# A change to a kernel

A Trainium2 kernel in Tile. Each change is traced through the code before it is run; then its result is given, and at the end why.

## The inputs

From the reference program:

~~~python
D_MODEL = 1024
BATCH = 1
SEQ = 256
DEPTH = 2
CHUNK = 64
Q_BLOCK = 128
ROPE_THETA = 10000.0
RMS_EPS = 1e-6
D_FF = 2816
DA_HEADS = 4
DA_HEAD_DIM = 64
DA_V_DIM = 2 * DA_HEAD_DIM
DA_WIDTH = DA_HEADS * DA_V_DIM
ML_HEADS = 4
ML_QK_DIM = 64
ML_V_DIM = 128
ML_WIDTH = ML_HEADS * ML_V_DIM
ML_CONV = 4
ML_QK_COLS = 2 * ML_HEADS * ML_QK_DIM
MIX_WIDTH = DA_WIDTH + ML_WIDTH
COLS = (DA_HEADS * 2 * DA_HEAD_DIM, DA_HEADS * 2 * DA_HEAD_DIM, DA_WIDTH,
        ML_QK_COLS, ML_WIDTH, ML_WIDTH, 2 * ML_HEADS)
SPLIT_IDX = tuple(int(s) for s in np.cumsum(COLS)[:-1])
IN_COLS = int(sum(COLS))
kernel_name = 'hybrid_diffattn_mlstm_macaron'
_drawn_inputs = setup_inputs
def setup_inputs(seed: int = 0) -> dict:
    key = jax.random.key(seed)
    ks = jax.random.split(key, 13)
    f32 = jnp.float32
    x = jax.random.normal(ks[0], (BATCH, SEQ, D_MODEL), f32)
    ffn_w_in = jax.random.normal(ks[1], (DEPTH, 2, D_MODEL, 2 * D_FF), f32) * D_MODEL ** -0.5
    ffn_w_out = jax.random.normal(ks[2], (DEPTH, 2, D_FF, D_MODEL), f32) * D_FF ** -0.5
    norm_gains = 1.0 + 0.05 * jax.random.normal(ks[3], (DEPTH, 6, D_MODEL), f32)
    mix_w_in = jax.random.normal(ks[4], (DEPTH, D_MODEL, IN_COLS), f32) * D_MODEL ** -0.5
    mix_w_out = jax.random.normal(ks[5], (DEPTH, MIX_WIDTH, D_MODEL), f32) * MIX_WIDTH ** -0.5
    da_lambda = 0.1 * jax.random.normal(ks[6], (DEPTH, 4, DA_HEAD_DIM), f32)
    da_subln_g = 1.0 + 0.05 * jax.random.normal(ks[7], (DEPTH, DA_V_DIM), f32)
    ml_conv_w = jax.random.normal(ks[8], (DEPTH, ML_CONV, ML_QK_COLS), f32) * ML_CONV ** -0.5
    ml_conv_b = 0.01 * jax.random.normal(ks[9], (DEPTH, ML_QK_COLS), f32)
    ml_gate_b = jnp.concatenate([
        0.1 * jax.random.normal(ks[10], (DEPTH, ML_HEADS), f32),
        jax.random.uniform(ks[11], (DEPTH, ML_HEADS), f32, minval=3.0, maxval=6.0)], axis=-1)
    ml_norm_g = 1.0 + 0.05 * jax.random.normal(ks[12], (DEPTH, ML_V_DIM), f32)
    return {'x': x, 'ffn_w_in': ffn_w_in, 'ffn_w_out': ffn_w_out, 'norm_gains': norm_gains,
            'mix_w_in': mix_w_in, 'mix_w_out': mix_w_out, 'da_lambda': da_lambda,
            'da_subln_g': da_subln_g, 'ml_conv_w': ml_conv_w, 'ml_conv_b': ml_conv_b,
            'ml_gate_b': ml_gate_b, 'ml_norm_g': ml_norm_g}
def setup_inputs(seed=0):
    import zlib
    import numpy as np
    out = dict(_drawn_inputs(seed))
    spreads = {}
    factors = {'ml_conv_b': 7.249}
    for name, (base, spread) in spreads.items():
        noise = np.random.default_rng([zlib.crc32(name.encode()), seed]).standard_normal(out[name].shape)
        drawn = base * np.exp(spread * noise) if base else spread * noise
        out[name] = __import__('jax').numpy.asarray(drawn.astype(out[name].dtype))
    for name, factor in factors.items():
        out[name] = (out[name] * factor).astype(out[name].dtype)
    return out
~~~

## The kernel

This version passes the check below. Parts that the changes do not touch are left out, as marked.

~~~python
import contextlib
import math
import numpy as np
import concourse.bass as bass
from concourse import mybir
F32 = mybir.dt.float32
F32R = mybir.dt.float32r
AF = mybir.ActivationFunctionType
ALU = mybir.AluOpType
AX = mybir.AxisListType
PSUM = bass.MemoryType.PSUM
P = 128
D = 1024
S = 256
NT = S // P
L = 2
DFF = 2816
NC_FF = DFF // 256
KT = D // P
CH = P
EPS = 1e-6
BIG = -1.0e30
DEFER = 3
AHEAD = 2
AT = (0, 2, 6, 6, 7, 22, 24, 24, 24, 24, 36, 31, 24, 38, 34, 40, 40, 52, 52, 57, 61, 60, 61, 67, 67, 69, 71, 78, 74, 74, 78, 84)
FIRST = """W5 T000 T001 A000 A001 B000 B001 W1 T002 T003 H00 L00 A002 A003 B002 B003 W1 M000 H01 L01
# ... lines 27 to 29 left out
SCRATCH = 1024
FILL = 896
CFILL = 384
PIECES_FFN = 3 * NC_FF
MIX_GROUPS = (1536, 0, 512, 2048, 1024, 2560)
PIECES_MIX = 2 * len(MIX_GROUPS) + 4
PIECES_LAYER = 2 * PIECES_FFN + PIECES_MIX
C1 = (("wg", (L, KT, 8)), ("rope", (2, NT, 64)), ("convw", (L, 4, 4)), ("convb", (L, 4)),
      ("gda", (L,)), ("gml", (L,)), ("gateb", (L, 8)))
def _lam_init(l):
    return 0.8 - 0.6 * math.exp(-0.3 * l)
def _pack(inp):
# ... lines 42 to 47 left out
    def ffn(at, l, f):
        a = w_in[l, f].reshape(2, 4, P, 2, NC_FF, 256)
        a = a.transpose(4, 0, 2, 1, 3, 5).reshape(NC_FF, 2, P, 2048)
        b = w_out[l, f].reshape(NC_FF, 2, P, D).transpose(0, 2, 1, 3).reshape(NC_FF, P, 2048)
        order = [a[0, 0], a[0, 1]]
        for c in range(1, NC_FF):
            order += [a[c, 0], a[c, 1], b[c - 1]]
        for piece in order + [b[NC_FF - 1]]:
            w[at] = piece
            at += 1
    for l in range(L):
        at = l * PIECES_LAYER
        ffn(at, l, 0)
        at += PIECES_FFN
        for n, lo in enumerate(MIX_GROUPS):
            a = m_in[l][:, lo:lo + 512].reshape(2, 4, P, 512).transpose(0, 2, 1, 3)
            w[at + 2 * n:at + 2 * n + 2] = a.reshape(2, P, 2048)
# ... lines 65 to 78 left out
    inv = (f32(10000.0) ** (-np.arange(0, 64, 2, dtype=f32) / f32(64))).astype(f32)
    ang = np.arange(S, dtype=f32)[:, None] * inv[None, :]
    cos, sin = np.cos(ang).astype(f32), np.sin(ang).astype(f32)
    rope = np.stack([np.concatenate([cos, cos], 1), np.concatenate([-sin, sin], 1)])
    s = np.arange(P)[:, None]
    j = np.arange(P)[None, :]
    mask = np.where((s // CH == j // CH) & (s <= j), 0.0, BIG).astype(f32)
    first = (np.arange(S) % CH == 0)
    scan = np.stack([np.where(first, 0.0, 1.0), np.where(first, BIG, 0.0)]).astype(f32)
    def everywhere(v):
        return np.broadcast_to(np.asarray(v).reshape(1, -1), (P, np.asarray(v).size))
# ... lines 90 to 102 left out
class _Trunk:
    def __init__(self, tc, a, out, pools):
        self.tc, self.nc, self.a, self.out = tc, tc.nc, a, out
        self.const, self.wr, self.wl, self.wh, self.tr, self.k2, self.k4, self.ded, self.hp, self.sm, self.ps = pools
        self.piece_at = 0
        self.n = 0
        self.turns = []
        self.halves = 0
        self.lend = True
    def name(self, s):
        self.n += 1
        return f"{s}_{self.n}"
    TAGS = {"kwn": ("kwn", 2), "aT0": ("aT0", 1), "aT1": ("aT1", 1)}
    for _n in ("nat", "ra", "rb", "rv", "tmp", "y", "so", "xg"):
        TAGS[_n] = ("ev", 5)
    def t2(self, nm, shape=(P, 512), dt=F32):
        tag, bufs = self.TAGS.get(nm, ("k2", 4))
        return self.k2.tile(list(shape), dt, tag=tag, bufs=bufs, name=self.name(nm))
    def t4(self, nm, shape):
        return self.k4.tile(list(shape), F32, tag="k4", name=self.name(nm))
    def small(self, nm, shape, bufs=None):
        return self.sm.tile(list(shape), F32, tag=nm, name=self.name(nm))
    def junk_tile(self, n=512):
        return self.k2.tile([P, n], mybir.dt.bfloat16, tag="junk", bufs=2, name=self.name("junk"))
    def bank(self, tag, shape=(P, 512)):
        return self.ps.tile(list(shape), F32, tag=tag, name=self.name(tag))
    def bank_pin(self, shape=(P, 512)):
        return self.ps.tile(list(shape), F32, tag="pin", bufs=2, name=self.name("pin"))
    def bank_tr(self, shape=(P, 512)):
        return self.ps.tile(list(shape), F32, tag="ptr", bufs=2, name=self.name("ptr"))
    def bank_bk(self, shape=(P, 512)):
        return self.ps.tile(list(shape), F32, tag="bk", bufs=4, name=self.name("bk"))
    def constants(self):
        t = self.const.tile([P, P + L * 3 * KT], F32, name="c_0")
        self.nc.scalar.dma_start(t, self.a["c0"])
        self.ident, self.gpre = t[:, 0:P], t[:, P:]
    def constants_mix(self):
        nc, a = self.nc, self.a
        c1 = self.const.tile([P, sum(math.prod(v) for _, v in C1)], F32, name="c_1")
        self.after(nc.sync.dma_start(c1, a["c1"]), [self.load])
        at = 0
        for name, shape in C1:
            n = math.prod(shape)
            dims = " ".join("abc"[:len(shape)])
            v = c1[:, at:at + n].rearrange(f"p ({dims}) -> p {dims}", **dict(zip("abc", shape)))
            setattr(self, name, v)
            at += n
        self.scan = self.const.tile([100, 2, S], F32, name="c_scan")
        self.after(nc.sync.dma_start(self.scan.rearrange("p a b -> p (a b)"), a["scan"]), [self.load])
        for l in range(L):
            nc.gpsimd.tensor_scalar(self.gda[:, l:l + 1], self.gda[:, l:l + 1], 1.0 - _lam_init(l), None, op0=ALU.mult)
        nc.gpsimd.tensor_scalar(self.gml, self.gml, 0.5, None, op0=ALU.mult)
        self.wgc = self.const.tile([P, L, KT, 16], F32R, name="c_wgc")
        ia = nc.scalar.activation(self.wgc[:, :, :, 0:8], self.wg, AF.Copy)
        iv = nc.vector.tensor_tensor(self.wgc[:, :, :, 8:16], self.wg, self.wgc[:, :, :, 0:8].bitcast(F32), op=ALU.subtract)
        self.fold = self.const.tile([16, 8], F32, name="c_fold")
        self.after(nc.vector.tensor_tensor(self.fold, self.ident[0:16, 0:8], self.ident[0:16, 8:16], op=ALU.add), [iv])
        mraw = self.t2("mraw", (P, P))
        self.after(nc.sync.dma_start(mraw, a["mask"]), [self.load])
        self.mask = self.const.tile([P, P], F32R, name="c_mask")
        self.identr = self.const.tile([P, P], F32R, name="c_identr")
        nc.scalar.activation(self.mask, mraw, AF.Copy)
        self.after(nc.scalar.activation(self.identr, self.ident, AF.Copy), [ia])
        lamv = self.t2("lamv", (P, L, 4, 64))
        self.after(nc.sync.dma_start(lamv.rearrange("p l a b -> p l (a b)"), a["lam"].partition_broadcast(P)), [self.load])
        prod = self.t2("lamp", (P, L, 2, 64))
        nc.vector.tensor_tensor(prod, lamv[:, :, 0::2, :], lamv[:, :, 1::2, :], op=ALU.mult)
        sums = self.const.tile([P, L, 2], F32, name="c_lams")
        nc.vector.tensor_reduce(sums, prod, axis=AX.X, op=ALU.add)
        self.lamsum = sums
        self.neglam = self.const.tile([P, L], F32, name="c_neglam")
        self.g2 = self.ded.tile([P, NT, 2, 4, 32], F32, name="g2")
        nc.gpsimd.memset(self.g2, 0.0)
        self.hot = self.const.tile([100, 4], F32, name="c_hot")
        ih = nc.vector.tensor_reduce(self.hot, self.ident[0:100].rearrange("p (a b) -> p b a", a=4)[:, 0:4, :], axis=AX.X,
                                     op=ALU.add)
        self.after(ih, [iv])
        self.ul = self.ded.tile([100, S], F32R, name="ul")
        nc.gpsimd.memset(self.ul.bitcast(F32), 0.0)
        for p in (64, 96):
            nc.gpsimd.memset(self.ul[p:p + 4].bitcast(F32), 1.0)
        self.md = self.ded.tile([100, NT, 4, P], F32R, name="md")
        nc.gpsimd.memset(self.md.bitcast(F32), 0.0)
        for t in range(NT):
            i = nc.scalar.activation(self.md[0:36, t], self.hot[0:36].unsqueeze(2).broadcast_to([36, 4, P]), AF.Copy)
            self.after(i, [ia])
        self.hotp = self.const.tile([36, 2, P], F32R, name="c_hotp")
        self.after(nc.vector.tensor_copy(self.hotp.rearrange("p a (b d) -> p (a b) d", b=2),
                                         self.hot[0:36].unsqueeze(2).broadcast_to([36, 4, 64])), [iv])
        self.qk = self.ded.tile([P, 4, S], F32, name="qk")
        self.qd = self.ded.tile([P, 2, CH], F32, name="qd")
        self.vx = self.ded.tile([P, NT, 4, P + 1], F32, name="vx")
        self.wt = self.ded.tile([P, NT, 2, 2, P], F32, name="wt")
        nc.gpsimd.memset(self.vx, 1.0)
        self.xpad = self.ded.tile([P, 4, S + 3], F32, name="xpad")
        nc.gpsimd.memset(self.xpad[:, :, 0:3], 0.0)
    def after(self, ins, others):
        for o in others:
            self.tc.add_manual_dep(ins.ins, o.ins.name, mybir.DependencyInfo(
                mybir.DependencyClass.NoSync, mybir.DependencyReason.DATA), reason="turn")
    def table(self, name, last=None):
        self.loaded = self.nc.scalar.preload_act_table_set(name)
        self.after(self.loaded, self.users + ([last] if last else []))
        self.users = []
    def func(self, *args, **kw):
        i = self.nc.scalar.activation(*args, **kw)
        self.after(i, [self.loaded])
        self.users.append(i)
        return i
    def piece(self):
        parts = self.begin_piece()
        return [parts(), parts()]
    def begin_piece(self):
        nc, i = self.nc, self.piece_at
        self.piece_at += 1
        raw = self.raw_tile(i)
        self.load = nc.sync.dma_start(raw.rearrange("p a b -> p (a b)"), self.a["w"][i])
        js = iter(range(2))
        def part():
            j = next(js)
            lo, hi = self.half_tiles(i, j)
            ia = nc.scalar.activation(hi, raw[:, j], AF.Copy)
            iv = nc.vector.tensor_tensor(lo, raw[:, j], hi.bitcast(F32), op=ALU.subtract)
            for oa, ov in self.turns.pop(0) if self.turns else ():
                self.after(ia, [oa] if oa else [])
                self.after(iv, [ov] if ov else [])
            return hi, lo
        return part
    def half_tiles(self, i, j):
        pools = (self.k4, "k4", self.k4, "k4") if self.lend and self.halves % 10 in (2, 5, 8) else (self.wl, "wl", self.wh, "wh")
        self.halves += 1
        return [pools[n].tile([P, 1024], F32R, tag=pools[n + 1], name=f"{nm}_{i}_{j}") for n, nm in ((0, "wl"), (2, "wh"))]
    def raw_tile(self, i):
        return self.wr.tile([P, 2, 1024], F32, tag="wr", name=f"wr_{i}")
    def start(self):
        nc, a = self.nc, self.a
        sp, act = nc.sync, nc.scalar
        def load_x(q, t, hf, c=slice(0, 512)):
            q.dma_start(self.x[t][:, hf * 512 + c.start:hf * 512 + c.stop], a["x"][t, hf][:, c])
        def load_w(q, i, k, n=1):
            if k == 0:
                self.early[i] = self.raw_tile(i)
            q.dma_start(self.early[i].rearrange("p a b -> p (a b)")[:, k * 512:(k + n) * 512].rearrange("p (k c) -> p k c", k=n),
                        a["w"][i].rearrange("a b -> (a b)").rearrange("(k p c) -> p k c", k=4, p=P)[:, k:k + n])
        self.constants()
        load_x(sp, 0, 0, slice(0, 256))
        load_x(sp, 0, 0, slice(256, 512))
        load_w(act, 0, 0)
        load_w(sp, 0, 1)
# ... lines 252 to 260 left out
    def first_chunk(self, pins, xT):
        nc = self.nc
        ptr, th, tl, hi, lo = {}, {}, {}, {}, {}
        def T(t, hf, k):
            if k % 2 == 0:
                bank = (self.bank_pin if hf else self.bank_bk)((P, 4, P)) if k else self.bank_tr((P, 4, P))
                for j in range(k, k + 2):
                    ptr[t, hf, j] = bank[:, j, :]
            if k == 0:
                th[t, hf] = self.tr.tile([P, 4, P], F32R, tag="th", name=self.name("th"))
                tl[t, hf] = self.tr.tile([P, 4, P], F32R, tag="tl", name=self.name("tl"))
                xT[t].append((th[t, hf], tl[t, hf]))
            at = (4 * hf + k) * P
            nc.tensor.transpose(ptr[t, hf, k], self.x[t][:, at:at + P], self.ident)
        def gain(hf, k):
            return self.gpre[:, 4 * hf + k:4 * hf + k + 1]
        def A(t, hf, k):
            nc.scalar.activation(th[t, hf][:, k], ptr[t, hf, k], AF.Copy, scale=gain(hf, k))
        def B(t, hf, k):
            nc.vector.scalar_tensor_tensor(tl[t, hf][:, k], ptr[t, hf, k], gain(hf, k), th[t, hf][:, k].bitcast(F32),
                                           op0=ALU.mult, op1=ALU.subtract)
        def raw(i, k):
            return self.early[i].rearrange("p a b -> p (a b)")[:, k * 512:(k + 1) * 512]
        def H(i, k):
            if k % 2 == 0:
                lo[i, k // 2], hi[i, k // 2] = self.half_tiles(i, k // 2)
            self.cast = nc.scalar.activation(self.cols({k // 2: (hi[i, k // 2], lo[i, k // 2])}, k)[0], raw(i, k), AF.Copy)
        def L(i, k):
            wh, wl = self.cols({k // 2: (hi[i, k // 2], lo[i, k // 2])}, k)
            self.split = nc.vector.tensor_tensor(wl, raw(i, k), wh.bitcast(F32), op=ALU.subtract)
        def M(t, i, k):
            wh, wl = self.cols({k // 2: (hi[i, k // 2], lo[i, k // 2])}, k)
            xh, xl = th[t, i][:, k], tl[t, i][:, k]
            start, stop = (i, k) == (0, 0), (i, k) == (1, 3)
            nc.tensor.matmul(pins[t], xh, wh, start=start, stop=False)
            nc.tensor.matmul(pins[t], xl, wh, start=False, stop=False)
            nc.tensor.matmul(pins[t], xh, wl, start=False, stop=stop)
        ops = dict(T=T, A=A, B=B, H=H, L=L, M=M, W=self.warm)
        for step in FIRST.split():
            ops[step[0]](*(int(c) for c in step[1:]))
    def warm(self, n):
        bank = self.bank_bk()
        for _ in range(n):
            self.nc.tensor.matmul(bank, self.zero[:, 0:P], self.zero, start=True, stop=True)
    @staticmethod
    def cols(piece, k):
        c = slice((k % 2) * 512, (k % 2) * 512 + 512)
        hi, lo = piece[k // 2]
        return hi[:, c], lo[:, c]
    def mm3(self, ps, xh, xl, wh, wl, start, stop):
        mm = self.nc.tensor.matmul
        mm(ps, xh, wh, start=start, stop=False)
        mm(ps, xh, wl, start=False, stop=False)
        mm(ps, xl, wh, start=False, stop=stop)
    def rsqrt(self, ss, width=1):
        r = self.small(f"rs{width}", (P, width))
        self.nc.gpsimd.tensor_tensor(r, ss, self.half[:, :width], op=ALU.pow)
        return r
    def prenorm(self, t, gi):
        return [self.prenorm_half(t, gi, hf) for hf in range(2)]
    def prenorm_half(self, t, gi, hf):
        nc, x = self.nc, self.x[t]
        ptr = self.bank_tr((P, 4, P))
        for k in range(4):
            nc.tensor.transpose(ptr[:, k, :], x[:, (4 * hf + k) * P:(4 * hf + k + 1) * P], self.ident)
        xg = self.t2("xg", (P, 4, P))
        th = self.tr.tile([P, 4, P], F32R, tag="th", name=self.name("th"))
        tl = self.tr.tile([P, 4, P], F32R, tag="tl", name=self.name("tl"))
# ... lines 329 to 331 left out
        iv = nc.vector.tensor_tensor(tl, xg, th.bitcast(F32), op=ALU.subtract)
        self.last = (ia, iv)
        return th, tl
    def square(self, t, hf, ss):
        return self.nc.scalar.activation(self.junk_tile(), self.x[t][:, hf * 512:hf * 512 + 512], AF.Square,
                                         scale=1.0 / 32, accum_out=ss[:, hf:hf + 1])
    def rstd(self, t):
        ss = self.small("ss", (P, 2))
        for hf in range(2):
            self.square(t, hf, ss)
        return self.rsqrt_sum(ss, EPS)
    def rsqrt_sum(self, ss, eps):
        s1 = self.small("s1", (P, 1))
        self.nc.vector.scalar_tensor_tensor(s1, ss[:, 0:1], eps, ss[:, 1:2], op0=ALU.add, op1=ALU.add)
        return self.rsqrt(s1)
    def load_gpost(self, gi):
        g = self.const.tile([P, D], F32, tag="gpost", bufs=1, name=self.name("gpost"))
        self.after(self.nc.sync.dma_start(g, self.a["gpost"][gi].partition_broadcast(P)), [self.load])
        return g
    def postnorm(self, t, po, g, half, store=False):
        nc, x = self.nc, self.x[t]
        ss = self.small("ssp", (P, 2))
        tmp = [self.t2("tmp") for _ in range(2)]
        def square(hf):
            return nc.scalar.activation(self.junk_tile(), po[hf], AF.Square, scale=1.0 / (16 if half else 32),
                                        accum_out=ss[:, hf:hf + 1])
        def scaled(hf):
            nc.vector.tensor_tensor(tmp[hf], po[hf], g[:, hf * 512:hf * 512 + 512], op=ALU.mult)
        square(0)
        scaled(0)
        ia = square(1)
        r = self.rsqrt_sum(ss, EPS * (4 if half else 1))
        scaled(1)
        for lo, n in ((0, 512), (512, 256), (768, 256)) if store else ((0, 512), (512, 512)):
            c, k = slice(lo, lo + n), slice(lo % 512, lo % 512 + n)
            iv = nc.vector.scalar_tensor_tensor(x[:, c], tmp[lo // 512][:, k], r, x[:, c], op0=ALU.mult, op1=ALU.add)
            if store:
                (nc.scalar if lo == 512 else nc.sync).dma_start(self.out[t][:, c], x[:, c])
        return ia, iv
    def run(self, phases):
        xT, r, last = [], [], []
        def enter(t, ph):
            xT.append(self.prenorm(t, ph))
            last.append(self.last)
        region = contextlib.ExitStack()
        post = []
        for ph in range(phases):
            half = ph % 3 != 1
            now = (xT, r)
            seen = 0
            self.turns = [[], [], [], [], last[:1], post] if ph else []
            for step in (self.ffn if half else self.mixer)(now, ph):
                if step == "second":
                    enter(1, ph)
                    r.append(self.rstd(1))
                    self.turns = [last[1:]] * 6
                elif step == "running":
                    region.close()
                elif step == "middle":
                    if ph == 0:
                        self.constants_mix()
                elif step == "ending":
                    region.enter_context(self.tc.manual_schedule(engines={mybir.EngineType.PE}))
                elif step == "next":
                    if ph + 1 < phases:
                        xT, r, last = [], [], []
                        enter(0, ph + 1)
                else:
                    post = [self.postnorm(seen, step[1], step[2], half, ph + 1 == phases)]
                    seen += 1
                    if seen == NT and ph + 1 < phases:
                        r.append(self.rstd(0))
        region.close()
    def ffn_hidden(self, pin, r):
        nc = self.nc
        sil = self.t2("sil", (P, 256))
        self.func(sil, pin[:, 0:256], AF.Silu, scale=r)
        h = self.t2("h", (P, 256))
        nc.vector.scalar_tensor_tensor(h, pin[:, 256:512], r, sil, op0=ALU.mult, op1=ALU.mult)
        return h
    def ffn_split(self, h):
        nc = self.nc
        ptr = self.bank_tr((P, 2, P))
        for k in range(2):
            nc.tensor.transpose(ptr[:, k, :], h[:, k * P:(k + 1) * P], self.ident)
        hh = self.hp.tile([P, 2, P], F32R, tag="hh", name=self.name("hh"))
        hl = self.hp.tile([P, 2, P], F32R, tag="hl", name=self.name("hl"))
        nc.scalar.activation(hh, ptr, AF.Copy)
        nc.vector.tensor_tensor(hl, ptr, hh.bitcast(F32), op=ALU.subtract)
        return hh, hl
    def ffn_evac(self, pin, r):
        return self.ffn_split(self.ffn_hidden(pin, r))
    def ffn(self, pre, gi_post):
        xT, r = pre
        def in_piece(t, kh, pin, w):
            xh, xl = xT[t][kh]
            for k in range(4):
                self.mm3(pin, xh[:, k, :], xl[:, k, :], *self.cols(w, k),
                         start=kh == 0 and k == 0, stop=kh == 1 and k == 3)
        def out_part(c, t, h, wo):
            hh, hl = h[t]
            for hf in range(2):
                for k in range(2):
                    self.mm3(po[t][hf], hh[:, k, :], hl[:, k, :], *self.cols(wo, 2 * k + hf),
                             start=c == 0 and k == 0, stop=c == NC_FF - 1 and k == 1)
        po, pend = None, []
        if not xT:
            xT += [[], []]
            pins = [self.bank_bk() for _ in range(NT)]
            self.piece_at = 2
            with self.tc.manual_schedule(engines={mybir.EngineType.PE, mybir.EngineType.Activation, mybir.EngineType.DVE}):
                self.first_chunk(pins, xT)
            self.turns = [[(self.cast, self.split)]]
            for t in range(NT):
                ss = self.small("ss", (P, 2))
                for hf in range(2):
                    self.after(self.square(t, hf, ss), [self.cast])
                r.append(self.rsqrt_sum(ss, EPS))
            h = [self.ffn_evac(pins[t], r[t]) for t in range(NT)]
            begin = 1
        else:
            w0 = [self.piece(), self.piece()]
            w1 = [self.piece()]
            pa, pa1 = self.bank_pin(), self.bank_pin()
            in_piece(0, 0, pa, w0[0])
            in_piece(0, 1, pa, w0[1])
            ha = self.ffn_hidden(pa, r[0])
            yield "second"
            in_piece(0, 0, pa1, w1[0])
            ha = self.ffn_split(ha)
            pb = self.bank_pin()
            in_piece(1, 0, pb, w0[0])
            in_piece(1, 1, pb, w0[1])
            yield "running"
            w1.append(self.piece())
            in_piece(0, 1, pa1, w1[1])
            hb = self.ffn_evac(pb, r[1])
            pend = [(0, [ha, hb], self.piece())]
            pb1 = self.bank_pin()
            ha1 = self.ffn_evac(pa1, r[0])
            in_piece(1, 0, pb1, w1[0])
            in_piece(1, 1, pb1, w1[1])
            po = [[self.bank_bk() for _ in range(2)] for _ in range(NT)]
            for t in range(NT):
                out_part(0, t, *pend[0][1:])
            pend = []
            h = [ha1, self.ffn_evac(pb1, r[1])]
            begin = 2
        for c in range(begin, NC_FF):
            ws = [self.piece(), self.piece()]
            pend.append((c - 1, h, self.piece()))
            if c == 3:
                g = self.load_gpost(gi_post)
                yield "middle"
            pins = [self.bank_pin() for _ in range(NT)]
            for kh in range(2):
                for t in range(NT):
                    in_piece(t, kh, pins[t], ws[kh])
            if c == NC_FF - 1:
                break
            h = [self.ffn_evac(pins[t], r[t]) for t in range(NT)]
            if len(pend) == DEFER - 1 or po is None:
                if po is None:
                    po = [[self.bank_bk() for _ in range(2)] for _ in range(NT)]
                cc, hc, wo = pend.pop(0)
                for t in range(NT):
                    out_part(cc, t, hc, wo)
        yield "ending"
        h = [self.ffn_evac(pins[0], r[0]), None]
        pend.append((c, h, self.piece()))
        out_part(pend[0][0], 0, *pend[0][1:])
        h[1] = self.ffn_evac(pins[1], r[1])
        for p in pend[1:]:
            out_part(p[0], 0, *p[1:])
        yield "done", po[0], g
        for p in pend[:-1]:
            out_part(p[0], 1, *p[1:])
        yield "next"
        out_part(pend[-1][0], 1, *pend[-1][1:])
        yield "done", po[1], g
    def mixer(self, pre, gi_post):
        m = _Mixer(self, pre, gi_post // 3)
        ws = [self.piece(), self.piece()]
        self.lend = False
        ws1 = [self.piece()]
        pins, pins1 = [self.bank_pin()], [self.bank_pin()]
        m.part(0, 0, pins[0], ws[0])
        m.part(0, 1, pins[0], ws[1])
        m.gate_part(0)
        m.conv_input(0, pins[0])
        yield "second"
        m.part(0, 0, pins1[0], ws1[0])
        m.conv_input_t(0)
        pins.append(self.bank_pin())
        ws1.append(self.piece())
        m.gate_part(1)
        gpost = []
        m.traverse(self, pins[1], ws, pins1, ws1, lambda: gpost.append(self.load_gpost(gi_post)))
        gpost = gpost[0]
        self.lend = True
        ws = [self.piece() for _ in range(4)]
        po = [[self.bank_bk() for _ in range(2)] for _ in range(NT)]
        def outp(t, part, hf):
            for k in range(4):
                yh, yl = m.yT[t][part]
                self.mm3(po[t][hf], yh[:, k, :], yl[:, k, :], *self.cols(ws[2 * part + k // 2], 2 * (k % 2) + hf),
                         start=part == 0 and k == 0, stop=part == 1 and k == 3)
        outp(0, 0, 0)
        m.outputs_ml(0)
        outp(0, 0, 1)
        outp(0, 1, 0)
        m.outputs_ml(1)
        outp(0, 1, 1)
        yield "done", po[0], gpost
        outp(1, 0, 0)
        outp(1, 0, 1)
        yield "next"
        outp(1, 1, 0)
        outp(1, 1, 1)
        yield "done", po[1], gpost
    def lambdas(self):
        nc = self.nc
        self.func(self.lamsum, self.lamsum, AF.Exp)
        for i in range(L):
            n = self.neglam[:, i:i + 1]
            nc.vector.tensor_tensor(n, self.lamsum[:, i, 1:2], self.lamsum[:, i, 0:1], op=ALU.subtract)
            nc.vector.tensor_scalar(n, n, -_lam_init(i), None, op0=ALU.add)
class _Mixer:
    def __init__(self, tr, pre, l):
        self.tr, self.l = tr, l
        self.xT, self.r = pre
        self.yT = [[None, None] for _ in range(NT)]
        self.conved = None
        self.rot, self.qkT, self.so, self.p = [], [], [], {}
        self.aT, self.lsum, self.hn, self.y = [None] * NT, [None] * NT, [None] * NT, [None] * NT
        nc = tr.nc
        self.T, self.mm, self.act = nc.tensor.transpose, nc.tensor.matmul, nc.scalar.activation
        self.stt, self.tt = nc.vector.scalar_tensor_tensor, nc.vector.tensor_tensor
        self.ts = nc.vector.tensor_scalar
    def traverse(self, tr, pin, ws, pins1, ws1, load_gpost):
        steps = [(lambda k=k: self.part_step(1, k // 4, k % 4, pin, ws[k // 4])) for k in range(8)]
        late = {8: [lambda: self.conv_input(1, pin)]}
        def group(evac, pieces, pins, order=((0, 0), (0, 1), (1, 0), (1, 1))):
            for kh, t in order:
                for k in range(4):
                    steps.append(lambda t=t, kh=kh, k=k: self.part_step(t, kh, k, pins(t), pieces[kh]))
                if kh == 1:
                    late.setdefault(len(steps), []).append(lambda t=t: evac(pins(t), t))
        def new_bank():
            banks = {}
            def get(t):
                if t not in banks:
                    banks[t] = tr.bank_pin()
                return banks[t]
            return get
        b1 = {0: pins1[0]}
        def pin1(t):
            if t not in b1:
                b1[t] = tr.bank_pin()
            return b1[t]
        group(self.rope, ws1, pin1, order=((1, 0), (0, 1), (1, 1)))
        casts = []
        for evac in (self.rope, self.values_ml, self.values_da, self.output_gate):
            at = len(steps)
            pieces = [[None, None], [None, None]]
            for kh in range(2):
                begin = []
                for j in range(2):
                    def cast(kh=kh, j=j, pieces=pieces, begin=begin):
                        if not begin:
                            begin.append(tr.begin_piece())
                        pieces[kh][j] = begin[0]()
                    casts.append((at + 8 * kh + 2 * j, cast))
            group(evac, pieces, new_bank())
        stages = {}
        for at, stage in self.stages():
            stages.setdefault(at, []).append(stage)
        stages.setdefault(50, []).append(load_gpost)
        for s in range(len(steps) + 1):
            while casts and casts[0][0] <= s + AHEAD:
                casts.pop(0)[1]()
            for f in late.get(s, []) + stages.get(s, []):
# ... lines 614 to 616 left out
    def stages(self):
        return zip(AT, (
            self.gate_copy,
            self.gate_inputs,
# ... lines 621 to 651 left out
    def part(self, t, kh, pin, w):
        for k in range(4):
            self.part_step(t, kh, k, pin, w)
    def part_step(self, t, kh, k, pin, w):
        xh, xl = self.xT[t][kh]
        self.tr.mm3(pin, xh[:, k, :], xl[:, k, :], *self.tr.cols(w, k), start=kh == 0 and k == 0, stop=kh == 1 and k == 3)
    def transposed(self, a, tag="ptr"):
        ptr = self.tr.bank_tr((P, 4, P)) if tag == "ptr" else self.tr.bank_bk((P, 4, P))
        for b in range(4):
            self.T(ptr[:, b, :], a[:, b * P:(b + 1) * P], self.tr.ident)
        return ptr
    def hilo(self, ptr, gain):
        th = self.tr.tr.tile([P, 4, P], F32R, tag="th", name=self.tr.name("yh"))
        tl = self.tr.tr.tile([P, 4, P], F32R, tag="tl", name=self.tr.name("yl"))
        self.act(th, ptr, AF.Copy, scale=gain)
        self.stt(tl, ptr, gain, th.bitcast(F32), op0=ALU.mult, op1=ALU.subtract)
        return th, tl
    def conv_input(self, t, pin):
        tr = self.tr
        if t == 0:
            self.xpad = tr.xpad
        nat = tr.t2("nat")
        with tr.tc.high_priority():
            self.act(nat, pin, AF.Copy, scale=self.r[t])
        self.nat = nat
    def conv_input_t(self, t):
        self.act(self.xpad[:, :, 3 + t * P:3 + (t + 1) * P], self.transposed(self.nat), AF.Copy)
    def conv(self, blocks):
        tr, l = self.tr, self.l
        if self.conved is None:
            self.conved = tr.t4("conv", (P, 4, S))
        conv = self.conved
        for b in blocks:
            self.act(conv[:, b, :], self.xpad[:, b, 0:S], AF.Identity, scale=tr.convw[:, l, b, 0:1],
                     bias=tr.convb[:, l, b:b + 1])
            for j in range(1, 4):
                self.stt(conv[:, b, :], self.xpad[:, b, j:j + S], tr.convw[:, l, b, j:j + 1], conv[:, b, :],
                         op0=ALU.mult, op1=ALU.add)
    def conv_silu(self):
        tr, conv = self.tr, self.conved
        tr.func(tr.qk, conv, AF.Silu)
        self.q, self.kT = tr.qk[:, 0:2, :], tr.qk[:, 2:4, :]
        tr.table("exp_and_others")
    def gate_part(self, t):
        tr, l, mm = self.tr, self.l, self.mm
        if t == 0:
            self.pgt = tr.bank_bk((16, NT, P))
        for kt in range(KT):
            xh, xl = (v[:, kt % 4, :] for v in self.xT[t][kt // 4])
            mm(self.pgt[:, t, :], tr.wgc[:, l, kt, :], xh, start=kt == 0, stop=False)
            mm(self.pgt[:, t, :], tr.wgc[:, l, kt, :], xl, start=False, stop=kt == KT - 1)
    def gate_copy(self):
        self.gT = self.tr.t2("gT", (16, NT, P))
        self.tr.table("natural_log_exp_and_others", self.act(self.gT, self.pgt, AF.Copy))
    def gate_inputs(self):
        tr, l, gT = self.tr, self.l, self.gT
        pg = tr.bank_bk((P, NT, 8))
        self.gn = tr.small("gn", (P, NT, 8))
        for t in range(NT):
            self.mm(pg[:, t, :], gT[:, t, :], tr.fold, start=True, stop=True)
        for t in range(NT):
            self.stt(self.gn[:, t, :], pg[:, t, :], self.r[t], tr.gateb[:, l, :], op0=ALU.mult, op1=ALU.add)
        for t in range(NT):
            tr.nc.gpsimd.tensor_copy(tr.g2[:, t, 0, :, 0:4], self.gn[:, t, 0:4].unsqueeze(1).broadcast_to([P, 4, 4]))
    def gate_logs(self):
        tr, gn = self.tr, self.gn
        lg = self.lg = tr.small("lg", (P, NT, 4))
        self.stt(lg, gn[:, :, 4:8], -1.0, gn[:, :, 4:8], op0=ALU.mult, op1=ALU.min)
        tr.func(lg, lg, AF.Exp)
        tr.func(lg, lg, AF.Ln, bias=1.0)
        if self.l == 0:
            tr.lambdas()
    def gate_log_f(self):
        for t in range(NT):
            self.stt(self.tr.g2[:, t, 1, :, 0:4], self.gn[:, t, 4:8].unsqueeze(1).broadcast_to([P, 4, 4]), 0.0,
                     self.lg[:, t].unsqueeze(1).broadcast_to([P, 4, 4]), op0=ALU.min, op1=ALU.subtract)
    def gate_rows(self):
        tr, T, g2 = self.tr, self.T, self.tr.g2
        ptg = self.ptg = tr.bank_bk((100, 2, S))
        for i in (1, 0):
            for t in range(NT):
                T(ptg[:, i, t * P:(t + 1) * P], g2[:, t, i].rearrange("p a b -> p (a b)")[:, 0:100], tr.ident)
# ... lines 734 to 755 left out
    def gate_exps(self, t):
        tr = self.tr
        cols = slice(t * P, t * P + P)
        pe = tr.bank_bk()
        self.mm(pe, tr.ul[:, cols], tr.md[:, t].rearrange("p h j -> p (h j)"), start=True, stop=False)
        self.mm(pe, tr.identr, tr.mask.unsqueeze(1).broadcast_to([P, 4, P]), start=False, stop=True)
        eE = tr.t2("eE")
        tr.func(eE, pe, AF.Exp)
        self.eE.append(eE)
    def gate_decays(self):
        tr, tt = self.tr, self.tt
        bc, u, M = (v[0:36] for v in (self.bc, self.u, self.M))
        ex = self.ex = tr.t4("ex", (36, 2, S))
        tt(ex[:, 0, 0:CH], u[:, 0:CH], M[:, CH - 1:CH].broadcast_to([36, CH]), op=ALU.subtract)
        tt(ex[:, 0, CH:S], self.mp[0:36, 1:2].broadcast_to([36, CH]), M[:, CH:S], op=ALU.subtract)
        self.stt(ex[:, 1, :], bc, -1.0, M, op0=ALU.mult, op1=ALU.subtract)
        tr.func(ex, ex, AF.Exp)
        tr.table("silu_and_others")
        eh = self.eh = tr.t2("eh", (36, CH), F32R)
        self.act(eh, ex[:, 0, CH:S], AF.Copy)
        tt(eh[32:36], ex[32:36, 0, CH:S], eh[32:36].bitcast(F32), op=ALU.subtract)
    def weighted_qk(self):
        tr, nc = self.tr, self.tr.nc
        pdb = tr.bank_bk((P, 2, CH))
        for pr in range(2):
            self.mm(pdb[:, pr, :], tr.hotp[:, pr, :], self.eh, start=True, stop=True)
        ptn = tr.bank_bk((P, 1 + NT, 4))
        for n, row in enumerate((self.ex[0:4, 0, 0:P], self.ex[0:4, 1, 0:P], self.ex[0:4, 1, P:S])):
            self.T(ptn[:, n, :], row, tr.ident[0:4, 0:4])
        self.wem = tr.small("wem", (P, 1 + NT, 4))
# ... lines 786 to 793 left out
    def intra_weights(self):
        tr, mm = self.tr, self.mm
        pss = [tr.bank_bk((P, NT, 2, P)) for _ in range(2)]
        for t in range(NT):
            cols = slice(t * P, t * P + P)
            for pr in range(2):
                for hh in range(2):
                    rows = slice(hh * 64, hh * 64 + 64)
                    mm(pss[hh][:, t, pr, :], self.kT[rows, pr, cols], self.q[rows, pr, cols], start=True, stop=True)
        for t in range(NT):
            for hh in range(2):
                eE = self.eE[t].rearrange("p (a b j) -> p a b j", a=2, b=2)
                self.stt(tr.wt[:, t, :, hh, :], pss[hh][:, t], 0.125, eE[:, :, hh, :], op0=ALU.mult, op1=ALU.mult)
    def rope(self, pin, t):
        tr, tt = self.tr, self.tt
        v, a, b = tr.t2("rv"), tr.t2("ra"), tr.t2("rb")
        v8, a8, b8 = (i.rearrange("p (g d) -> p g d", g=8) for i in (v, a, b))
        with tr.tc.high_priority():
            self.act(v, pin, AF.Copy, scale=self.r[t])
            tt(a8, v8, tr.rope[:, 0, t, :].unsqueeze(1).broadcast_to([P, 8, 64]), op=ALU.mult)
            for lo, hi in ((0, 32), (32, 0)):
                sn = tr.rope[:, 1, t, lo:lo + 32].unsqueeze(1).broadcast_to([P, 8, 32])
                tt(b8[:, :, lo:lo + 32], v8[:, :, hi:hi + 32], sn, op=ALU.mult)
            tt(a, a, b, op=ALU.add)
        self.rot.append(a)
    def roped(self, i, t, scale):
        if t == 0:
            self.qkT.append(self.tr.t4("qkT", (P, 4, S)))
        self.act(self.qkT[i][:, :, t * P:(t + 1) * P], self.transposed(self.rot[2 * i + t]), AF.Copy, scale=scale)
    def values_da(self, pin, t):
        if t == 0:
            self.vd = self.tr.t4("vd", (P, NT, 512))
        with self.tr.tc.high_priority():
            self.act(self.vd[:, t, :], pin, AF.Copy, scale=self.r[t])
    def scores(self, t, h0):
        tr, nc = self.tr, self.tr.nc
        nk, nh = P * (t + 1), 4 // (t + 1)
        if h0 == 0:
            self.aT[t] = tr.t2(f"aT{t}", (P, t + 1, 4, P))
            self.mx = tr.small("mx", (P, 2, 4))
            self.lsum[t] = tr.small("lsum", (P, 2, 4))
        hs = slice(h0, h0 + nh)
        pcs = [tr.bank_bk((P, nh, nk)) for _ in range(2)]
        for h in range(nh):
            for c in range(2):
                rows = slice(c * 64, c * 64 + 64)
                self.mm(pcs[c][:, h, :], self.qkT[0][rows, h0 + h, t * P:(t + 1) * P],
                        self.qkT[1][rows, h0 + h, 0:nk], start=True, stop=True)
        for c in range(2):
            nc.vector.memset(pcs[c][0:64, :, nk - 64:nk], BIG)
            nc.vector.tensor_reduce(self.mx[:, c, hs], pcs[c], axis=AX.X, op=ALU.max, negate=True)
        if t:
            p = [tr.t2("p", (P, 2, nk)) for _ in range(nh)]
# ... lines 847 to 856 left out
    def combine(self, t, h0):
        tr, nc, l = self.tr, self.tr.nc, self.l
        nk, nh = P * (t + 1), 4 // (t + 1)
        hs = slice(h0, h0 + nh)
        lsum, aT = self.lsum[t], self.aT[t]
        c1 = tr.small("c1", (P, nh))
# ... lines 863 to 871 left out
    def attend(self, t):
        tr, l = self.tr, self.l
        po = tr.bank_bk((P, 4, P))
        for h in range(4):
            for kt in range(t + 1):
                self.mm(po[:, h, :], self.aT[t][:, kt, h, :], self.vd[:, kt, h * P:(h + 1) * P],
                        start=kt == 0, stop=kt == t)
        ss = tr.small("ssa", (P, 4))
        for h in range(4):
            self.act(tr.junk_tile(P), po[:, h, :], AF.Square, scale=2.0 ** -3.5, accum_out=ss[:, h:h + 1])
        l2 = tr.small("l2", (P, 4))
        self.tt(l2, self.lsum[t][:, 0, :], self.lsum[t][:, 0, :], op=ALU.mult)
        self.stt(ss, l2, EPS, ss, op0=ALU.mult, op1=ALU.add)
        sc = tr.rsqrt(ss, 4)
        y = tr.t2("y", (P, 4, P))
        self.tt(y, po, sc.unsqueeze(2).broadcast_to([P, 4, P]), op=ALU.mult)
        self.y[t] = y
    def attended(self, t):
        y = self.transposed(self.y[t].rearrange("p h e -> p (h e)"))
        self.yT[t][0] = self.hilo(y, self.tr.gda[:, self.l:self.l + 1])
    def values_ml(self, pin, t):
        with self.tr.tc.high_priority():
            self.act(self.tr.vx[:, t, :, 0:P], pin.rearrange("p (h e) -> p h e", h=4),
                                            AF.Copy, scale=self.r[t])
    def state(self):
        tr = self.tr
        pd = tr.bank_bk((P, 2, P + 1))
        for pr in range(2):
            for hh in range(2):
                self.mm(pd[hh * 64:hh * 64 + 64, pr, :], self.kwn[:, 2 * pr + hh, :], tr.vx[:, 0, 2 * pr + hh, :],
                        start=True, stop=True)
        self.C = tr.small("C", (P, 2, P + 1))
        tr.nc.vector.tensor_copy(self.C, pd)
    def numerators(self, t):
        tr, mm = self.tr, self.mm
        num = [tr.bank_bk((P, 2, P + 1)) for _ in range(2)]
        for pr in range(2):
            for hh in range(2):
                mm(num[hh][:, pr, :], tr.wt[:, t, pr, hh, :], tr.vx[:, t, 2 * pr + hh, :],
                   start=pr == 0, stop=t == 0, skip_group_check=True)
        if t:
            for pr in range(2):
                for hh in range(2):
                    rows = slice(hh * 64, hh * 64 + 64)
                    mm(num[hh][:, pr, :], tr.qd[rows, pr, :], self.C[rows, pr, :], start=False, stop=True,
                       skip_group_check=True)
        return num
    def output_gate(self, pin, t):
        tr = self.tr
        rh = tr.small("rhalf", (P, 1))
        self.ts(rh, self.r[t], 0.5, None, op0=ALU.mult)
        so = tr.t2("so", (P, 4, P))
        with tr.tc.high_priority():
            tr.func(so.rearrange("p h e -> p (h e)"), pin, AF.Tanh, scale=rh)
        self.stt(so, so, 1.0, self.hn[t], op0=ALU.add, op1=ALU.mult)
        self.so.append(so)
    def normed_ml(self, t):
        tr, act, tt = self.tr, self.act, self.tt
        num = self.numerators(t)
        ss = tr.small("ssm", (P, 4))
        dm = tr.small("dm", (P, 4))
        for h in range(4):
            act(tr.junk_tile(P), num[h % 2][:, h // 2, 0:P], AF.Square, scale=2.0 ** -3.5, accum_out=ss[:, h:h + 1])
        for hh in range(2):
            act(dm[:, hh::2], num[hh][:, :, P], AF.Abs)
        tt(dm, dm, self.wem[:, 1 + t, :], op=ALU.max)
        tt(dm, dm, dm, op=ALU.mult)
        self.stt(ss, dm, EPS, ss, op0=ALU.mult, op1=ALU.add)
        self.ts(ss, ss, 1e-37, 1e37, op0=ALU.max, op1=ALU.min)
        sc = tr.rsqrt(ss, 4)
        y = tr.t2("hn", (P, 4, P))
        for hh in range(2):
            tt(y[:, hh::2, :], num[hh][:, :, 0:P], sc[:, hh::2].unsqueeze(2).broadcast_to([P, 2, P]), op=ALU.mult)
        self.hn[t] = y
    def outputs_ml(self, t):
        y = self.transposed(self.so[t].rearrange("p h e -> p (h e)"))
        self.yT[t][1] = self.hilo(y, self.tr.gml[:, self.l:self.l + 1])
def _trunk(tc, a, out, phases=3 * L):
    nc = tc.nc
    with contextlib.ExitStack() as st:
        def pool(name, bufs, **kw):
            return st.enter_context(tc.tile_pool(name=name, bufs=bufs, **kw))
        fill = pool("fill", 1)
        fill.tile([P, FILL // 4], F32, name="fill")
        wr, wl, wh, trp, k4 = pool("wr", 3), pool("wl", 7), pool("wh", 7), pool("tr", 6), pool("k4", 6)
        hp, k2, const, ded = pool("hp", 4), pool("k2", 10), pool("const", 1), pool("ded", 1)
        const.tile([P, CFILL // 4], F32, name="cfill")
        pools = (const, wr, wl, wh, trp, k2, k4, ded, hp, pool("sm", 2), pool("ps", 1, space=PSUM))
        tr = _Trunk(tc, a, out, pools)
        tr.x = [tr.const.tile([P, D], F32, name=f"x{t}") for t in range(NT)]
        tr.early = {}
        tr.start()
        tr.users = []
        tr.table("silu_and_others")
        tr.half = tr.const.tile([P, 16], F32, name="c_half")
        nc.gpsimd.memset(tr.half, -0.5)
        tr.run(phases)
def kernel(**inputs):
    import concourse.bacc as bacc
    import concourse.tile as tile
    from concourse.bass_utils import run_bass_kernel_spmd
    nc = bacc.Bacc("TRN2", target_bir_lowering=False, num_devices=1, dynamic_dma_scratch_size=SCRATCH)
    arrays, aps = {}, {}
    for name, v in _pack(inputs).items():
        arrays[f"in_{name}_dram"] = v
        aps[name] = nc.dram_tensor(f"in_{name}_dram", v.shape, mybir.dt.from_np(v.dtype), kind="ExternalInput").ap()
    out = nc.dram_tensor("out_0_dram", (NT, P, D), F32, kind="ExternalOutput").ap()
    with tile.TileContext(nc, schedule_with_timeline_sim=True) as tc:
        _trunk(tc, aps, out)
    res = run_bass_kernel_spmd(nc, [arrays], core_ids=[0])
    return res.results[0]["out_0_dram"].reshape(1, S, D)
~~~

## The check

Each version is built for the chip and then run in the instruction-level simulator with its race detector on. The run must end, and the outputs must be finite and agree with the reference within bounds. A version can fail by a data race, a semaphore race, a deadlock, NaN or inf, wrong values, a read of memory that it has not written, or a refusal by the build. The simulator fills memory that was never written with NaN and refuses most reads of bytes that still belong to an earlier tile. Tile gives a tile its slot at its first write; tiles of one tag take their slots in the order in which the code first writes them, while other ready work may be reordered; a deadlock over slots is found when the kernel is built. The race detector takes semaphore waits and drains, with what follows from them, as order. Queue order serves between TensorE's matmuls and transposes, except in the row-tile case below; on another engine it does not order a compute instruction's write after an earlier compute instruction's read, whatever the distance. It also counts as data races, when nothing orders them, two engines on one PSUM bank and 32-partition quadrant, reads included; two matmuls from different row tiles of one tiling mode into one bank and quadrant; and two Pool instructions in which different Q7 cores both read or both write the same 16 partitions, the cores being counted from each operand's start partition. A wait on an engine's compute instruction covers its earlier compute instructions. Most reads of SBUF or PSUM bytes last written under another tensor's name are refused, padding included.

## Change 1, to the kernel above

~~~diff
--- before.py
+++ after.py
@@ -434,6 +434,22 @@
                 for k in range(2):
                     self.mm3(po[t][hf], hh[:, k, :], hl[:, k, :], *self.cols(wo, 2 * k + hf),
                              start=c == 0 and k == 0, stop=c == NC_FF - 1 and k == 1)
+        def out_rows(c, h, wo):
+            last = [None] * 4
+            for turn in range(4):
+                for k in range(2):
+                    for n, (lhs, rhs) in enumerate(((0, 0), (0, 1), (1, 0))):
+                        for half in range(2):
+                            b = (turn + 2 * half) % 4
+                            t, hf = divmod(b, 2)
+                            rows = slice(half * 64, half * 64 + 64)
+                            i = self.nc.tensor.matmul(po[t][hf], h[t][lhs][rows, k, :], self.cols(wo, 2 * k + hf)[rhs][rows],
+                                                      start=c == 0 and (turn, k, n) < (2, 0, 0) and (k, n) == (0, 0),
+                                                      stop=False, skip_group_check=True)
+                            if turn > 1 and (k, n) == (0, 0):
+                                self.tc.add_manual_dep(i.ins, last[b].ins.name, mybir.DependencyInfo(
+                                    mybir.DependencyClass.Sync, mybir.DependencyReason.DATA), reason="half")
+                            last[b] = i
         po, pend = None, []
         if not xT:
             xT += [[], []]
@@ -472,8 +488,7 @@
             in_piece(1, 0, pb1, w1[0])
             in_piece(1, 1, pb1, w1[1])
             po = [[self.bank_bk() for _ in range(2)] for _ in range(NT)]
-            for t in range(NT):
-                out_part(0, t, *pend[0][1:])
+            out_rows(0, *pend[0][1:])
             pend = []
             h = [ha1, self.ffn_evac(pb1, r[1])]
             begin = 2
@@ -494,8 +509,7 @@
                 if po is None:
                     po = [[self.bank_bk() for _ in range(2)] for _ in range(NT)]
                 cc, hc, wo = pend.pop(0)
-                for t in range(NT):
-                    out_part(cc, t, hc, wo)
+                out_rows(cc, hc, wo)
         yield "ending"
         h = [self.ffn_evac(pins[0], r[0]), None]
         pend.append((c, h, self.piece()))
~~~

### Trace

1. The diff, hunk by hunk.
 - Hunk 1 adds `out_rows(c, h, wo)`. It writes the four `po[t][hf]` banks (tag `bk`) and reads `h` and the `wo` halves by rows 0..63 and 64..127. It adds `Sync` edges through `last`.
 - Hunk 2 makes chunk 0 of a later FFN call `out_rows(0, ...)` instead of two `out_part` calls.
 - Hunk 3 does the same in the chunk loop. `out_part` stays after "ending".

2. Bank walk: `b = (turn + 2 * half) % 4`.
 - Turn 0: rows 0..63 to bank 0, rows 64..127 to bank 2.
 - Turn 1: banks 1 and 3.
 - Turn 2: banks 2 and 0.
 - Turn 3: banks 3 and 1.
 Each bank gets both halves, two turns apart. Within a turn the row tiles use different banks. `divmod(b, 2)` gives t = 0,0,1,1 and hf = 0,1,0,1, all four `po` tiles.

3. Do the sums match? Per bank there are 2 halves x 2 k x 3 products, each over 64 rows: hh·wh, hh·wl, hl·wh, as in `mm3`. `self.cols(wo, 2 * k + hf)` is the same index as in `out_part`. Only the addition order changes. The sums agree.

4. Start flags. `(turn, k, n) < (2, 0, 0)` means turn 0 or 1. With c == 0 and (k, n) == (0, 0), banks 0 and 2 start in turn 0, banks 1 and 3 in turn 1, once each. M = 128, so the start covers all four quadrants of its bank. Turns 2 and 3 add, as the Trainium skill's PSUM page states for a set bit. No `first_mm` falls on a half-summed bank.

5. Operands. `h[t][lhs][rows, k, :]` is [64, 128] and the weight slice [64, 512], both F32R from the same start partition, 0 or 64. Output is 512 fp32, one bank. `intra_weights` shows 64-row operands at partition 64 in a printed line, though in F32. `h` is a list of (hh, hl) pairs in both calls, and `po` is bound before either. `stop=False` throughout is followed by the last `out_part` with `stop`; the Trainium skill gives `last_mm` no hardware effect. `skip_group_check` is already used in `numerators`; whether a builder check objects to the later `out_part` without it is not shown.

6. Inside one call, does the second row tile race with the first? At turn 2, k = n = 0, half 0 has b = 2. `last[2]` is turn 0, half 1, k = 1, n = 2, the bank's last write by the other tile. Half 1 takes `last[0]`, likewise. Turn 3 takes banks 3 and 1 from turn 1. The edge is `Sync`, so a wait, and later matmuls of the same row tile follow in queue order. Every edge points backwards in code, so no cycle arises.

7. Between calls, `last = [None] * 4` is new and turn 0 has no edge. Call 1 writes bank 0 last from rows 64..127 (turn 2), and call 2 writes it first from rows 0..63. Queue order alone does not serve. Does something else order them?

8. Trips first. In the first FFN, c = 1 pops chunk 0; c = 2 has one pending and pops none; c = 3 has two and pops chunk 1; c = 4 pops chunk 2; c = 9 pops chunk 7; c = 10 breaks. Later FFNs call chunk 0 before the loop, then chunk 1 at c = 3. The closest junction is therefore call 1 at c = 3 to call 2 at c = 4.

9. At c = 4 the code puts `in_piece` (48 matmuls) and `ffn_evac` between the calls. The `Silu` waits on the pin's last matmul, which covers earlier TensorE work, call 1 included. DVE's `h` waits on ACT, and the transpose waits on DVE. With this order a semaphore chain joins call 1 to call 2. The transpose must then be queued before call 2.

10. Could call 2 be scheduled before that transpose? Its `h` (chunk 2) and `wo` (loaded at c = 3) are ready early, so ready work may move. A second chain has to be looked for.
 Weight halves: residues 2, 5, 8 of ten use `k4` (6 slots, 3 pairs), the other seven use `wl`/`wh` with 7 slots. With n the first half of c = 4, c = 3 holds n-6..n-1 and `wo` of chunk 1 holds n-8 and n-7. The two halves of `ws[1]` at c = 4 are n+2 and n+3.

11. The first `in_piece(0, 1, ...)` matmul waits on the cast of n+2. While the casts of n+2 and n+3 run, TensorE has 24 `kh = 0` matmuls of 512 columns to do, about 5 us at the Trainium skill's 216 ns warm gap, against roughly 1 us per ACT cast of 1024 elements. No printed line forbids that call 2 slips ahead.

12. A middle trip, c = 6 (call 3 to call 4), and the last, c = 9 (call 6 to call 7), have the same spacing. Call 0 to call 1 spans at least the whole of chunk 2's evacuation. After call 7, "ending" places `ffn_evac(pins[0], ...)` before `out_part`, on pins filled at c = 10, under manual TensorE order; `out_part` uses the full 128 rows, not another row tile of the same mode.

13. Readers and slots. `wo` halves and `hh`/`hl` are written whole by ACT and DVE before either row slice is read. Their release depends on all accessors, both row tiles included. `postnorm` reads `po` only after the full-row `out_part`. No tile is added and no tag grows.

14. Weighing. Sums, starts, shapes and the in-call waits hold. The riskiest access is call c+1's turn-0 write to bank 0 after call c's turn-2 write from the other row tile. It has no edge of its own; it is ordered by the evacuation chain ending in `nc.tensor.transpose(ptr[:, k, :], h[:, k * P:(k + 1) * P], self.ident)`. A schedule that pulls a call ahead of that transpose would give a data race, which is possible but not the natural order. A pass is the likelier forecast, with a PSUM race as the main alternative.

Verdict before the run: it passes the check (chance of passing: 62 in 100).

### Result

The version failed with a data race.

~~~text
PsumBankConflict: PSUM bank conflict (core 0): PE WRITE(bk_57_410) and the earlier PE WRITE(bk_57_410) both use PSUM bank 3, partitions 0-31, and nothing orders them: the earlier instruction is PE instruction #144 and engine PE is only synchronized with PE instructions through #118. PSUM collision: two Tensor Engine matmuls from different row tiles (stationary operands at SBUF partitions 64 and 0, tiling mode 64x128) write the same PSUM bank quadrant (partitions 0-127 and 0-127) without ordering. The PE array runs different row tiles of one tiling mode concurrently; on trn2 this is NRT error 1004 (PSUM_COLLISION) at 4 or more fp32 columns per matmul and silently wrong sums at 1-2 columns.
Prior Instruction I-423 :  PE Matmult out=[dt.float32@bk_57_410_set:[[512, 128], [1, 512]]] in=[dt.float32r@wh_4_1_333_set+65536:[[1024, 64], [1, 512]], dt.float32r@hl_42_303_set+16512:[[256, 64], [1, 128]]] start_tensor_calc=False stop_tensor_calc=False tile_size=(64, 128) tile_position=(64, 0) 
Current Instruction I-436 :  PE Matmult out=[dt.float32@bk_57_410_set:[[512, 128], [1, 512]]] in=[dt.float32r@wh_4_0_329_set:[[1024, 64], [1, 512]], dt.float32r@hh_41_302_set:[[256, 64], [1, 128]]] start_tensor_calc=False stop_tensor_calc=False tile_size=(64, 128) tile_position=(0, 0) 
~~~

## Trying a fix

Both matmuls belong to call 0. By the name count, `bk_57` is `po[1][0]`, b = 2. Prior I-423 reads `hl_42` and `wh_4_1` at partition 64: turn 0, half 1, k = 1, n = 2. Twelve turn-1 matmuls follow. Current I-436 reads `hh_41` and `wh_4_0` at partition 0: turn 2, half 0, k = 0, n = 0. It is given a `Sync` edge to `last[2]`, which is I-423, yet #144 is beyond the synchronized #118. So the TensorE-to-TensorE edge of step 6 gave queue order only, which does not serve across row tiles. The two banks of turn 3 have the same slip, and step 7's call junctions have no edge. A repair needs a wait, here by a semaphore trip through another engine, or an explicit drain. Eight banks are taken, so separate banks per row tile do not fit.

~~~diff
--- before.py
+++ after.py
@@ -435,6 +435,6 @@
                     self.mm3(po[t][hf], hh[:, k, :], hl[:, k, :], *self.cols(wo, 2 * k + hf),
                              start=c == 0 and k == 0, stop=c == NC_FF - 1 and k == 1)
+        last = [None] * 4
         def out_rows(c, h, wo):
-            last = [None] * 4
             for turn in range(4):
                 for k in range(2):
@@ -447,7 +447,9 @@
                                                       start=c == 0 and (turn, k, n) < (2, 0, 0) and (k, n) == (0, 0),
                                                       stop=False, skip_group_check=True)
-                            if turn > 1 and (k, n) == (0, 0):
-                                self.tc.add_manual_dep(i.ins, last[b].ins.name, mybir.DependencyInfo(
-                                    mybir.DependencyClass.Sync, mybir.DependencyReason.DATA), reason="half")
+                            if last[b] is not None and (k, n) == (0, 0):
+                                gate = self.nc.vector.tensor_copy(self.half[:, 4 + b:5 + b], self.half[:, 0:1])
+                                for ins, on in ((gate, last[b]), (i, gate)):
+                                    self.tc.add_manual_dep(ins.ins, on.ins.name, mybir.DependencyInfo(
+                                        mybir.DependencyClass.Sync, mybir.DependencyReason.DATA), reason="half")
                             last[b] = i
         po, pend = None, []
~~~

Each bank handover now runs TensorE, VectorE, TensorE over two cross-engine `Sync` edges, and `last` lives through all calls of one FFN, so call junctions are covered too. The gate writes columns 4 to 7 of `half`, which `rsqrt` never reads, so no space or slot is added. Traced before it, the matmul depends on a later-traced gate; a scheduler that wants edges backwards in code could object. Cross-engine edges might also fail to become waits. A pass is somewhat likelier. Chance of passing: 62 in 100.

The patched version stopped with an error in the simulator.

~~~text
RuntimeError: I-1823: start=False matmul into bk_55_408 outside an open accumulation group in that PSUM bank (none started, already stopped, or the data belongs to another group): missing start=True?
~~~

### A second try, on top of the first

The run shows that the first cause held: it got past I-436 and I-423 without the bank conflict, and a second fault that the conflict hid now shows. `bk_55` is `po[0][0]`. I-1823 is a matmul with start=False and no `skip_group_check`, so it comes from `out_part` through `mm3`; its number, far beyond the 400s of call 0, fits the first `out_part` after "ending", chunk 8 with t = 0. `out_rows` gave that bank its only start=True, in call 0, together with `skip_group_check=True`, which evidently leaves no group open in the simulator's record. Step 5 left this open. The repair lets the first matmul of `out_rows` open the group, so the flag is dropped there and every matmul is checked.

~~~diff
--- before.py
+++ after.py
@@ -446,5 +446,5 @@
                             i = self.nc.tensor.matmul(po[t][hf], h[t][lhs][rows, k, :], self.cols(wo, 2 * k + hf)[rhs][rows],
                                                       start=c == 0 and (turn, k, n) < (2, 0, 0) and (k, n) == (0, 0),
-                                                      stop=False, skip_group_check=True)
+                                                      stop=False)
                             if last[b] is not None and (k, n) == (0, 0):
                                 gate = self.nc.vector.tensor_copy(self.half[:, 4 + b:5 + b], self.half[:, 0:1])
~~~

Each bank gets one start=True over all 128 partitions and 512 columns, then start=False matmuls of the same output, then the stop of `out_part`: one group, four banks open at once as before the change. All calls and later FFNs share these lines. `intra_weights` already runs half-row matmuls under the group check. What remains is a junction race in a later call or FFN, should a gate edge yield no wait there. A pass is likely. Chance of passing: 83 in 100.

The patched version passed the check.

The last run confirms the semaphore trips and the dropped flag together; the patched version was not run on a chip. A matmul that depends on a gate traced after it was built and simulated. The gates cure the race and keep two row tiles in different banks; each handover gives up its independence of VectorE's queue. No run tested the junction gates alone. Dropping `skip_group_check=True` puts more under the check. The second try leaves every operand, start and stop of the matmuls as it was, so by itself it only satisfies the simulator's group check; the cure of the race is the first try. It drops the flag from all matmuls of `out_rows` at once, so no run shows whether dropping it from the starting ones alone would do.

## Why change 1 failed

Tile leaves two TensorE accesses to one PSUM bank in queue order, and by the check that order does not serve across row tiles. `DependencyClass.Sync` between two matmuls added no wait to it. Before the change `out_part` was safe because it used all 128 rows.

The second fault has its own rule: in the simulator, a matmul with start=False that is under the group check must find an accumulation group that a checked start=True opened in its bank. `out_part` had opened its own groups at c == 0; the change left that start to a matmul outside the check.

A chip could be harmed by the first fault: the message gives error 1004 for two row tiles that run at once on one bank and quadrant from four columns, and these have 512; whether these two, 13 matmuls apart, would overlap on a chip is not shown.

The trace in hindsight. Step 6 went wrong: "The edge is `Sync`, so a wait". It found the right bank, turns and partner, then took the name of the dependency class for an emitted semaphore wait, although both ends are `self.nc.tensor.matmul`. Step 14 repeats the error with "the in-call waits hold", and so wrongly takes the write after a call boundary for the riskiest access.

Steps 7 to 11 looked for the race between calls instead. Their counts hold on recount (halves n-8 and n-7, 24 matmuls), and no run reported that race: the first message names a pair inside one call. The patched version gives those junctions edges too, since `last` outlives the call. The trace's alternative was a PSUM race, but at that other place.

Step 5 asked whether a builder check would object to the later `out_part` without `skip_group_check`, and left it there. The simulator's group check did object, once the race was gone. A forecast could have counted that open question as a second risk.

To carry over. When a change splits a TensorE contraction into row tiles that share a PSUM bank, check that the order between the tiles comes from a semaphore wait or an explicit drain; a manual `Sync` edge from matmul to matmul gave no wait here. Check too that the matmul that starts the group is under the group check if later ones are.
